# A change to a kernel

A Trainium2 kernel in Tile. Each change is traced through the code before it is run; then its result is given, and at the end why.

## The inputs

From the reference program:

~~~python
D_MODEL = 1024
BATCH = 1
SEQ = 1024
DEPTH = 1
GRID_W = 64
CTX_LEN = 256
D_MIX = D_MODEL
N_GROUPS = 4
D_GROUP = D_MIX // N_GROUPS
CONV_WIDTH = 31
FNET_HEADS = 4
FNET_HEAD_DIM = D_GROUP // FNET_HEADS
NA_HEADS = 4
NA_HEAD_DIM = D_GROUP // NA_HEADS
NA_WIN_ROWS = 8
NA_WIN_COLS = 16
NA_QBLOCK_COLS = 16
NA_KBLOCK_COLS = NA_QBLOCK_COLS + NA_WIN_COLS
SSM_GROUP_CH = 16
SSM_GROUPS = D_GROUP // SSM_GROUP_CH
SSM_STATE = 64
D_FF = 4 * D_MODEL
EPS = 1e-6
COLS_CONV = 2 * D_GROUP
COLS_FNET = D_GROUP
COLS_NA = 3 * D_GROUP
COLS_SSM = D_GROUP
IN_COLS = COLS_CONV + COLS_FNET + COLS_NA + COLS_SSM
kernel_name = "hybrid_parallel_group_dit_block"
_first_inputs = setup_inputs
_narrow_inputs = setup_inputs
~~~

The reference program's inputs, by name, type and shape:

~~~text
x: float32 [1, 1024, 1024]
c: float32 [1, 1024]
ctx: float32 [1, 256, 1024]
c_ctx: float32 [1024]
w_mod: float32 [1, 1024, 6144]
b_mod: float32 [1, 6144]
g_norm_mix: float32 [1, 1024]
w_in: float32 [1, 1024, 1792]
conv_w_dw: float32 [1, 31, 256]
conv_b_dw: float32 [1, 256]
conv_ln_g: float32 [1, 256]
conv_ln_b: float32 [1, 256]
conv_w_pw: float32 [1, 256, 256]
conv_b_pw: float32 [1, 256]
fnet_w: float32 [1, 256, 256]
fnet_b: float32 [1, 256]
na_rpb: float32 [1, 4, 15, 31]
ssm_a_re: float32 [1, 2, 16, 64]
ssm_a_im: float32 [1, 2, 16, 64]
ssm_log_dt: float32 [1, 2, 16]
ssm_b_re: float32 [1, 2, 16, 64, 16]
ssm_b_im: float32 [1, 2, 16, 64, 16]
ssm_c_re: float32 [1, 2, 16, 16, 64]
ssm_c_im: float32 [1, 2, 16, 16, 64]
ssm_d: float32 [1, 256]
ssm_w_glu: float32 [1, 256, 512]
ssm_b_glu: float32 [1, 512]
g_group: float32 [1, 1024]
w_out: float32 [1, 1024, 1024]
b_out: float32 [1, 1024]
g_norm_mlp: float32 [1, 1024]
w_ff1: float32 [1, 1024, 4096]
b_ff1: float32 [1, 4096]
w_ff2: float32 [1, 4096, 1024]
b_ff2: float32 [1, 1024]
g_final: float32 [1024]
~~~

## The kernel

This version passes the check below. Parts that the changes do not touch are left out, as marked.

~~~python
from contextlib import ExitStack
import numpy as np
import concourse.bass as bass
import concourse.tile as tile
from concourse import mybir
F32 = mybir.dt.float32
F32R = mybir.dt.float32r
I32 = mybir.dt.int32
AF = mybir.ActivationFunctionType
ALU = mybir.AluOpType
AX = mybir.AxisListType
PSUM = bass.MemoryType.PSUM
DRAM = bass.MemoryType.DRAM
P = 128
T = 1024
H = 512
TC = 256
EPS = 1e-6
# ... lines 19 to 25 stand in the diff
                  ("b_ff2", 8), ("g_group", 8), ("w_dw", 62), ("b_dw", 2),
                  ("ln_g", 2), ("ln_b", 2), ("b_pw", 2), ("b_fnet", 2), ("b_glu", 4),
                  ("ssm_d", 8), ("are", 16), ("aim", 16), ("cc", 16), ("g_final", 8), ("b_ff1", 32)):
    COLS[_name] = (_n, _w)
    _n += _w
NCOLS = _n
CST = {}
_n = 0
for _name, _w in (("ident", 128), ("bdc", 128), ("bds", 128), ("nidx", NQ), ("sel", 2), ("idk", 16),
                  ("rowm", 24), ("colm", 96)):
    CST[_name] = (_n, _w)
    _n += _w
NCST = _n
def ap(t, off, pat):
    return bass.AP(tensor=t.tensor, offset=t.offset + off, ap=[list(p) for p in pat])
def body(tc, A, out, dbg=None):
    nc = tc.nc
    V, S, G, PE, SP = nc.vector, nc.scalar, nc.gpsimd, nc.tensor, nc.sync
    dbg = dbg or {}
    X1 = 0
    SQ1 = V
    NG, NS, NM, NF, NA = False, False, True, False, True
    es = ExitStack()
    def open_pool(name, side=None, space=None, stack=None):
        kw = dict(name=name, bufs=1)
        if space is not None:
            kw["space"] = space
        if side is not None:
            kw["side"] = side
        if space is not DRAM:
            kw["reuse_waits"] = "tile"
        return (stack or es).enter_context(tc.tile_pool(**kw))
    def tap(name, src):
        if name in dbg:
            SP.dma_start(dbg[name], src)
    const = open_pool("const", "left")
    low = ExitStack()
    clow = open_pool("clow", "left", stack=low)
    wts = open_pool("wts", "left", stack=low)
    gv = open_pool("gv", "left", stack=low)
    hps = ExitStack()
    hp = open_pool("hp", "right", stack=hps)
    dram = open_pool("dram", space=DRAM)
    cur = {}
    def psum_phase(**tags):
        if cur:
            cur["stack"].close()
        cur["stack"] = ExitStack()
        cur["pool"] = open_pool("psum", space=PSUM, stack=cur["stack"])
        cur["tags"] = tags
    def ps_tile(tag, name, n=512):
        return cur["pool"].tile([P, n], F32, name=name, tag=tag, bufs=cur["tags"][tag])
    def mm_tile(name="mm"):
        return ps_tile("mm", name)
    def at_tile(name="at"):
        return ps_tile("at", name)
    def st_tile(name="st"):
        return ps_tile("st", name)
    psum_phase(mm=2, at=2, st=2, gv=1, gn=1)
    cols = clow.tile([P, NCOLS - 40], F32, name="cols")
    SP.dma_start(cols, A["cols"][:, 0:NCOLS - 40])
    colf = const.tile([P, 40], F32, name="colf")
    ident = const.tile([P, P], F32, name="ident")
    cst = clow.tile([P, NCST - P], F32, name="cst")
    def C(name, i=0, n=1):
        o, w = COLS[name]
        return cols[:, o + i:o + i + n]
    def CF(name, i=0, n=1):
        o, w = COLS[name]
        return colf[:, o - NCOLS + 40 + i:o - NCOLS + 40 + i + n]
    def K(name):
        o, w = CST[name]
        return cst[:, o - P:o - P + w]
    inv256 = clow.tile([P, P], F32, name="inv256")
    V.memset(inv256, 1.0 / 256)
    invc = const.tile([P, 2], F32, name="invc")
    V.memset(invc[:, 0:1], 1.0 / 1024)
    V.memset(invc[:, 1:2], 1.0 / 256)
    epsc = const.tile([P, 1], F32, name="epsc")
    V.memset(epsc, EPS)
# ... lines 106 to 113 left out
    S.activation(cth, cc, AF.Tanh, scale=0.5)
    V.scalar_tensor_tensor(sT[:, :, 0:2], cth.rearrange("p (k v) -> p k v", v=2), 1.0,
                           cc.rearrange("p (k v) -> p k v", v=2), ALU.add, ALU.mult)
    def gemv(pool, wm, n, place, pt=None):
        pg = (pt or st_tile)("pg")
        for k in range(8):
            q = k % 4
            PE.matmul(pg[32 * q:32 * q + 32, :n], sT[:, k, :], wm(k), start=k < 4, stop=k >= 4,
                      skip_group_check=True)
        rows = pool.tile([P, n], F32, name="gv_rows", tag="gv_rows", bufs=2)
        S.copy(rows, pg[:, :n])
# ... lines 125 to 129 left out
    def set_mod(t, k, src):
        V.tensor_scalar(mod[:, t, k, :src.shape[-1]], src, 0.5, C("b_mod", t * 8 + k), ALU.mult, ALU.add)
    def rsqrt(pool, src, n, scale=1.0):
        rt = lambda name, dt=F32: pool.tile([P, 4], dt, name=name, tag=name, bufs=2)[:, :n]
        x, f, t, g = rt("rx"), rt("rf"), rt("rt"), rt("rg", I32)
        V.tensor_scalar(x, src, scale, EPS, ALU.mult, ALU.add)
# ... lines 136 to 179 left out
        S.activation(hi, t, AF.Identity, bias=sh)
# ... lines 181 to 187 left out
    def load_w(src, lo_eng=None, name="w"):
        raw = wts.tile([P, 8, P], F32, name="wraw", tag="wraw", bufs=3)
        SP.dma_start(raw, src)
# ... lines 191 to 193 left out
        (lo_eng or G).tensor_tensor(lo, raw, hi.bitcast(F32), ALU.subtract)
        return hi, lo
    def mm3(o, pairs):
        n = len(pairs)
        for i, (sh, sl, mh, ml) in enumerate(pairs):
# ... lines 199 to 201 left out
    def split(dst_hi, dst_lo, src, lo_eng=None):
        S.activation(dst_hi, src, AF.Copy)
        (lo_eng or G).tensor_tensor(dst_lo, src, dst_hi.bitcast(F32), ALU.subtract)
    def group_norm_d(pool, g, src, dst):
        sq = [pool.tile([P, H], F32, name="gsq", tag="gsq", bufs=2) for _ in range(2)]
        for m in range(2):
            S.activation(sq[m], src[m], AF.Square)
        V.tensor_tensor(sq[0], sq[0], sq[1], ALU.add)
        rs = rstd_bc(pool, sq[0], H, 1, lambda name: ps_tile("gn", name), NG)
        for m in range(2):
            V.scalar_tensor_tensor(src[m], src[m], C("g_group", 2 * g + m), rs, ALU.mult, ALU.mult)
            SP.dma_start(dst[m], src[m])
# ... lines 214 to 232 left out
    def norm_x(hf, pb, k):
        a_, b_ = normchunk(p1, xt[hf][k], H, gsc[:, k, 0:1], mod[:, 0, k, 0:1], pb, "x", "h", hp)
        hh[hf].append(a_)
        hl[hf].append(b_)
# ... lines 237 to 245 left out
    def add_rstd(hf):
        pbs.append(sumsq(p1, xt[hf], H, (V, SQ1)[hf]))
        S.copy(pbs[hf], rstd_bc(p1, pbs[hf], H, 0, (mm_tile, at_tile)[hf], NS))
    load_x(0)
    SP.dma_start(ident, A["cst"][:, 0:P])
    for k in range(8):
# ... lines 252 to 255 left out
        gemv(p1, wm, 256, lambda b, src, k=k: set_mod(b, k, src))
        V.tensor_scalar(gsc[:, k, :], mod[:, 1, k, :], 1.0, C("g_mix", k), ALU.add, ALU.mult)
        if k < 3:
            cw[FIRST[k]] = load_w(A["w_in"][FIRST[k]], G)
# ... lines 260 to 272 left out
    def mods(n):
        for _ in range(n):
            i, rows = mod_state
            if i < MODS:
# ... lines 277 to 279 left out
                for k in range(8):
                    q = k % 4
                    PE.matmul(pg[32 * q:32 * q + 32, :], sT[:, k, :], wm[:, k, :], start=k < 4, stop=k >= 4,
                              skip_group_check=True)
            if rows is not None:
                t, k = divmod(i - 1, 8)
                c0 = 2 * P + 2 * (i - 1)
                PE.matmul(gvp[:, c0:c0 + 2], rows, K("sel"), start=True, stop=True, skip_group_check=True)
# ... lines 288 to 292 left out
            if i < MODS:
                mod_state[0], mod_state[1] = i + 1, gv.tile([P, P], F32, name="gv_rows", tag="gv_rows", bufs=2)
                S.copy(mod_state[1], pg)
    def x_steps(w, hf, done, tag="mm"):
        o = ps_tile(tag, "mm")
        for k in range(8):
            for i, (a_, b_) in enumerate(((w[0], hh), (w[0], hl), (w[1], hh))):
                PE.matmul(o, a_[:, k, :], b_[hf][k], start=k == 0 and i == 0, stop=k == 7 and i == 2)
# ... lines 301 to 309 left out
    def ev_ssm(m, hf, o):
        t = e2_tile("pS").rearrange("p (j c) -> p j c", j=8)
        S.copy(t[:, ::-1, :], o.rearrange("p (c j) -> p j c", j=8))
        S.dma_start(us_d[m * P:(m + 1) * P, :, 32 + hf * 64:96 + hf * 64], t)
    def ev_k(ti, hf, o):
        t = e2_tile("kt")
        S.copy(t, o)
        S.dma_start(k_d[(ti - 8) * P:(ti - 7) * P, TC + hf * H:TC + (hf + 1) * H], t)
    def ev_q(ti, hf, o):
        t = qt_[ti][:, hf * H:(hf + 1) * H]
        S.copy(t.rearrange("p (j r c) -> p j r c", j=4, c=16), o.rearrange("p (r j c) -> p j r c", j=4, c=16))
        S.dma_start(q_d[(ti - 6) * P:(ti - 5) * P, hf * H:(hf + 1) * H], t)
    def ev_u(ti, hf, o):
        t = e2_tile("ut")
        S.copy(t, o)
# ... lines 325 to 345 left out
    for m in range(2):
        o = c_tile(cw[12 + m])
        pC = xp.tile([P, 8, 32], F32, name="pC", tag="pC", bufs=1)
        S.copy(pC[:, ::-1, :], o[:, :TC].rearrange("p (c j) -> p j c", j=8))
        S.dma_start(us_d[m * P:(m + 1) * P, :, 0:32], pC)
    def k_ctx(ti):
        o = c_tile(cw[ti])
        kc = xp.tile([P, TC], F32, name="kc", tag="pC", bufs=1)
        S.copy(kc, o[:, :TC])
# ... lines 355 to 359 left out
    sp = open_pool("ssm", "right", stack=sset)
# ... lines 361 to 364 left out
    E_ = G
# ... lines 366 to 406 left out
    S.activation(sn, tau, AF.Sin, scale=TWO_PI)
    S.activation(s2, tau, AF.Sin, scale=PI_)
# ... lines 409 to 418 left out
    tt(mr, mr, cm, ALU.add)
    mi = pw_i[:, 1, :]
    zr, zi, iv, t0 = tn("zr"), tn("zi"), tn("iv"), tn("t0")
    tt(iv, are, are, ALU.mult)
    tt(t0, aim, aim, ALU.mult)
    tt(iv, iv, t0, ALU.add)
    V.reciprocal(iv, iv)
    tt(zr, mr, are, ALU.mult)
    tt(t0, mi, aim, ALU.mult)
    tt(zr, zr, t0, ALU.add)
    tt(zr, zr, iv, ALU.mult)
    tt(zi, mi, are, ALU.mult)
    tt(t0, mr, aim, ALU.mult)
    tt(zi, zi, t0, ALU.subtract)
    tt(zi, zi, iv, ALU.mult)
    def cmul(orr, oi, ar_, ai_, br_, bi_, shape, tg, eng, neg_i=False):
        def tmp_():
            if shape is None:
                return sp.tile([P, 2, 160], F32, name="cm", tag="ss", bufs=4).rearrange(
                    "p a b -> p (a b)")[:, :256].rearrange("p (a b) -> p a b", a=16)
            return tp.tile(shape, F32, name="cm", tag=tg, bufs=2)
        t1, t2 = tmp_(), tmp_()
        eng.tensor_tensor(t1, ai_, bi_, ALU.mult)
        eng.tensor_tensor(orr, ar_, br_, ALU.mult)
        eng.tensor_tensor(orr, orr, t1, ALU.subtract)
        eng.tensor_tensor(t2, ai_, br_, ALU.mult)
        eng.tensor_tensor(oi, ar_, bi_, ALU.mult)
        if neg_i:
            V.scalar_tensor_tensor(oi, oi, -1.0, t2, ALU.mult, ALU.subtract)
        else:
            eng.tensor_tensor(oi, oi, t2, ALU.add)
    def powstep(lo, n, base):
        bc = lambda t: t[:, base, None, :].to_broadcast([P, n, 16])
        cmul(pw_r[:, lo:lo + n, :], pw_i[:, lo:lo + n, :], bc(pw_r), bc(pw_i),
             pw_r[:, lo - base:lo - base + n, :], pw_i[:, lo - base:lo - base + n, :], [P, n, 16], f"pt{n}", E_)
    powstep(2, 1, 1)
    powstep(3, 2, 2)
    powstep(5, 4, 4)
    powstep(9, 1, 8)
    pa_r = sp.tile([P, 10, 16], F32, name="pa_r")
    pa_i = sp.tile([P, 10, 16], F32, name="pa_i")
    pb_r = sp.tile([P, 8, 16], F32, name="pb_r")
    pb_i = sp.tile([P, 8, 16], F32, name="pb_i")
    for dst, src in ((pa_r, pw_r), (pa_i, pw_i)):
        V.tensor_copy(dst[0:64], src[0:64])
        V.tensor_copy(dst[64:128], src[64:128, ::-1, :])
    for dst, src in ((pb_r, pw_r), (pb_i, pw_i)):
        V.tensor_copy(dst[0:64], src[0:64, 0:8, :])
        V.tensor_copy(dst[64:128], src[64:128, 7::-1, :])
    rho, th_h, th_l = [tn(n, sp) for n in ("rho", "thh", "thl")]
    th8 = tn("th8")
    tt(rho, Ee, Ee, ALU.mult)
    tt(rho, rho, rho, ALU.mult)
    tt(rho, rho, rho, ALU.mult)
    E_.tensor_scalar(th8, tau, 8.0, 1.0, ALU.mult, ALU.mult)
    frac(th8)
    E_.tensor_scalar(th_h, th8, 1536.0, 1536.0, ALU.add, ALU.subtract)
    tt(th_l, th8, th_h, ALU.subtract)
    bn = [sp.tile([P, 2, 160], F32, name="bn", tag="ss", bufs=4).rearrange("p a b -> p (a b)")[:, :256]
          for _ in range(2)]
    cn = sp.tile([P, 2, 256], F32, name="cn")
    for i in range(2):
        SP.dma_start(bn[i], A["bnat"][:, i, :])
    SP.dma_start(cn, A["cnat"])
    b3 = lambda t: t.rearrange("p (g m) -> p g m", g=16)
    bc16 = lambda t: t[:, :, None].to_broadcast([P, 16, 16])
    bb_r = sp.tile([P, 16, 16], F32, name="bb_r")
    bb_i = sp.tile([P, 16, 16], F32, name="bb_i")
    cmul(bb_r, bb_i, bc16(zr), bc16(zi), b3(bn[0]), b3(bn[1]), None, "ss", G)
    tst.close()
    bm = sp.tile([P, 2, 16, 32], F32, name="bm")
    G.memset(bm[:, :, :, 16:32], 0.0)
    G.tensor_copy(bm[:, 0, :, 0:16], bb_r)
    G.tensor_copy(bm[:, 1, :, 0:16], bb_i)
    GB = 2
    NB_ = 16 // GB
    fl = lambda t: t.rearrange("p g q -> p (g q)")
    v4 = lambda t: t.rearrange("p g (s m) -> p g s m", m=16)
    sp2 = open_pool("ssm2", "right", stack=sset)
    def tmp(name, w, tag):
        return sp2.tile([P, GB, w], F32, name=name, tag=tag, bufs=2)
    def tms(name, w):
        return sp.tile([P, GB, w], F32, name=name, tag="ss", bufs=4)
    cx_ = sp.tile([P, 2, GB, 240], F32, name="cx_")
    G.memset(cx_, 0.0)
    def ssm_setup(b):
        g0 = GB * b
        gs = slice(g0, g0 + GB)
        pbx = lambda t: t[:, :, gs].rearrange("p j g -> p g j")[:, :, :, None].to_broadcast([P, GB, 8, 16])
        bbx = lambda t: t[:, gs, None, :].to_broadcast([P, GB, 8, 16])
        wn = [tms(f"wn{i}", P) for i in range(2)]
        t1, t2 = tms("ws1", P), tms("ws2", P)
        G.tensor_tensor(v4(wn[0]), pbx(pb_r), bbx(bb_r), ALU.mult)
        G.tensor_tensor(v4(t1), pbx(pb_i), bbx(bb_i), ALU.mult)
        V.tensor_tensor(wn[0], wn[0], t1, ALU.subtract)
        G.tensor_tensor(v4(wn[1]), pbx(pb_r), bbx(bb_i), ALU.mult)
        G.tensor_tensor(v4(t2), pbx(pb_i), bbx(bb_r), ALU.mult)
        V.tensor_tensor(wn[1], wn[1], t2, ALU.add)
        ca = sp.tile([P, 2, GB, 160], F32, name="ca", tag="ca", bufs=3)
        pax = lambda t: t[:, :, gs].rearrange("p s g -> p g s")[:, :, :, None].to_broadcast([P, GB, 10, 16])
        cx = lambda i: b3(cn[:, i, :])[:, gs, None, :].to_broadcast([P, GB, 10, 16])
        t1, t2 = tms("cs1", 160), tms("cs2", 160)
        G.tensor_tensor(v4(ca[:, 0]), pax(pa_r), cx(0), ALU.mult)
        G.tensor_tensor(v4(t1), pax(pa_i), cx(1), ALU.mult)
        G.tensor_tensor(ca[:, 0], ca[:, 0], t1, ALU.subtract)
        G.tensor_tensor(v4(ca[:, 1]), pax(pa_r), cx(1), ALU.mult)
        G.tensor_tensor(v4(t2), pax(pa_i), cx(0), ALU.mult)
        V.scalar_tensor_tensor(ca[:, 1], ca[:, 1], -1.0, t2, ALU.mult, ALU.subtract)
        pk = st_tile("pk")
        fw, bw = slice(0, 64), slice(64, 128)
        S.copy(cx_[fw, :, :, 112:240], ca[fw, :, :, 0:128])
        S.copy(cx_[bw, :, :, 0:128], ca[bw, :, :, 32:160])
        for g in range(GB):
            for i in range(2):
                PE.matmul(pk[32 * g:32 * g + 32, 0:240], bm[:, i, g0 + g, :], cx_[:, i, g, :],
                          start=i == 0, stop=i == 1, skip_group_check=True)
        kt_ = sp.tile([32 * GB, 240], F32, name="kt_", tag="kt_", bufs=2)
        S.copy(kt_, pk[:32 * GB, :240])
        V.scalar_tensor_tensor(kt_[:, 112:128], K("idk")[:32 * GB], C("ssm_d", b)[:32 * GB],
                               kt_[:, 112:128], ALU.mult, ALU.add)
        tz = sp.tile([P, GB, P], F32, name="tz", tag="tz", bufs=3)
        for g in range(GB):
            o_ = (g0 + g) * 240
            SP.dma_start(ap(kb, o_, [[3840, 16], [1, 240]]), kt_[32 * g:32 * g + 16, :])
            SP.dma_start(tz[:, g, :], ap(kb, o_, [[16, 8], [3840, 16], [1, 128]]))
        wt = sp.tile([P, GB, 2, P], F32, name="wt", tag="wt", bufs=3)
        pt = st_tile("pt")
        for g in range(GB):
            for i in range(2):
                PE.transpose(pt[:, (2 * g + i) * P:(2 * g + i + 1) * P], wn[i][:, g, :], ident)
        S.copy(wt.rearrange("p a b c -> p (a b c)"), pt[:, :2 * GB * P])
        return ca, tz, wt
    def ssm_tables(b):
        g0 = GB * b
        ph, p2 = [sp2.tile([P, GB, NQ], F32, name=n, tag=n, bufs=1) for n in ("ph", "p2")]
        for g in range(GB):
            S.activation(ph[:, g, :], K("nidx"), AF.Copy, scale=th_h[:, g0 + g:g0 + g + 1])
        V.tensor_scalar(fl(p2), fl(ph), MAGIC, MAGIC, ALU.add, ALU.subtract)
        V.tensor_tensor(fl(ph), fl(p2), fl(ph), ALU.subtract)
        for g in range(GB):
            V.scalar_tensor_tensor(ph[:, g, :], K("nidx"), th_l[:, g0 + g:g0 + g + 1], ph[:, g, :],
                                   ALU.mult, ALU.subtract)
        V.tensor_scalar(fl(p2), fl(ph), MAGIC, MAGIC, ALU.add, ALU.subtract)
        V.tensor_tensor(fl(ph), fl(p2), fl(ph), ALU.subtract)
        snt = sp2.tile([P, GB, NQ], F32, name="snt", tag="sn", bufs=2)
        cst_ = sp2.tile([P, GB, NQ], F32, name="cst_", tag="cs_", bufs=2)
        S.activation(fl(snt), fl(ph), AF.Sin, scale=-TWO_PI)
        S.activation(fl(p2), fl(ph), AF.Sin, scale=PI_)
        S.activation(fl(cst_), fl(p2), AF.Square)
        V.tensor_scalar(fl(cst_), fl(cst_), -2.0, 1.0, ALU.mult, ALU.add)
        return snt, cst_
    def ssm_main(b, ca, tz, wt, snt, cst_):
        g0 = GB * b
        U = sp2.tile([P, GB, 192], F32, name="U", tag="U", bufs=2)
        for g in range(GB):
            SP.dma_start(U[:, g, 0:160], ap(us_d, (GB * b + g) * 16 * 1280, [[160, 8], [1280, 16], [1, 160]]))
        G.tensor_copy(U[:, :, 160:192], U[:, :, 0:32])
        Ss = sp2.tile([P, 2, GB, NQ], F32, name="Ss", tag="Ss", bufs=2)
        for g in range(GB):
            ps = at_tile("ps")
# ... lines 579 to 585 stand in the diff
        V.tensor_tensor(fl(r1), s_r, fl(cst_), ALU.mult)
        G.tensor_tensor(fl(r2), s_i, fl(snt), ALU.mult)
        V.tensor_tensor(fl(r3), s_i, fl(cst_), ALU.mult)
        G.tensor_tensor(fl(r4), s_r, fl(snt), ALU.mult)
        V.tensor_tensor(fl(r1), fl(r1), fl(r2), ALU.add)
# ... lines 591 to 600 stand in the diff
        G.tensor_tensor(h2_, Ss[:, 1, :, xs], snt[:, :, xs], ALU.mult)
        V.tensor_tensor(h3, Ss[:, 1, :, xs], cst_[:, :, xs], ALU.mult)
        G.tensor_tensor(h4, Ss[:, 0, :, xs], snt[:, :, xs], ALU.mult)
        V.tensor_tensor(h1, h1, h2_, ALU.subtract)
        V.tensor_tensor(h3, h3, h4, ALU.add)
        py = at_tile("py")
# ... lines 607 to 614 stand in the diff
            S.dma_start(ap(ys_d, (GB * b + g) * 16 * 1024, [[128, 8], [1024, 16], [1, 128]]), yt[:, g, :])
    ready = [ssm_setup(0) + ssm_tables(0)]
    for b in range(NB_):
        if b + 1 < NB_:
            ready.append(ssm_setup(b + 1) + ssm_tables(b + 1))
        ssm_main(b, *ready[b])
    tap("ys", ys_d)
    sset.close()
    mods(1)
    cw[9] = load_w(A["w_in"][9])
    for hf in range(2):
        ev_k(9, hf, x_tile(cw[9], hf))
    k_ctx(9)
    mods(0)
    for ti in (4, 5):
        w = load_w(A["w_in"][ti])
        for hf in range(2):
            ev_u(ti, hf, x_tile(w, hf))
            mods(2)
    wv = []
    for q in range(2):
        wv.append(load_w(A["w_v"][q]))
    wv = [[t.rearrange("p a b -> p (a b)").rearrange("p (k c) -> p k c", c=256) for t in w] for w in wv]
    for tb in range(10):
        o = mm_tile()
        pairs = []
        for k in range(8):
            if tb < 8:
                hf, b = divmod(tb, 4)
                a_, b_ = hh[hf][k][:, b * P:(b + 1) * P], hl[hf][k][:, b * P:(b + 1) * P]
            else:
                b = tb - 8
                a_, b_ = ch[k][:, b * P:(b + 1) * P], cl[k][:, b * P:(b + 1) * P]
            pairs.append((a_, b_, wv[k // 4][0][:, k % 4, :], wv[k // 4][1][:, k % 4, :]))
        mm3(o[:, :256], pairs)
        vt = xp.tile([P, 256], F32, name="vt", tag="vt", bufs=1)
        S.copy(vt, o[:, :256])
        if tb < 8:
            S.dma_start(v_d[tb * P:(tb + 1) * P, :], vt)
        else:
            S.dma_start(vc_d[(tb - 8) * P:(tb - 7) * P, :], vt)
    tap("v", v_d)
    cts.close()
    cs = ExitStack()
    cp = open_pool("conv", "left", stack=cs)
    vs = []
    for m in range(2):
        v = cp.tile([P, T + 30], F32, name=f"cv{m}")
        V.memset(v[:, 0:15], 0.0)
        V.memset(v[:, T + 15:T + 30], 0.0)
        vs.append(v)
    wdw = cp.tile([P, 62], F32, name="wdw")
    V.tensor_scalar(wdw, C("w_dw", 0, 62), 0.5, None, ALU.mult)
    def conv_in(m):
        w = load_w(A["w_in"][2 + m])
        gth = [cp.tile([P, H], F32, name="cth", tag="csq", bufs=2) for _ in range(2)]
        for hf in range(2):
            S.activation(gth[hf], x_tile(w, hf), AF.Tanh, scale=0.5)
        w = load_w(A["w_in"][m])
        for hf in range(2):
            V.scalar_tensor_tensor(vs[m][:, 15 + hf * H:15 + (hf + 1) * H], gth[hf], 1.0, x_tile(w, hf),
                                   ALU.add, ALU.mult)
    sh = open_pool("shared", "left", stack=cs)
    ka = open_pool("keys", "left", stack=cs)
    gl = ExitStack()
    gp = open_pool("glu", "left", stack=gl)
    q4 = lambda name, dt=F32: sh.tile([P, T], dt, name=name, tag="q4", bufs=9)
    norms = []
    conv_in(0)
    h2 = lambda t: t.rearrange("p (m c) -> p m c", m=2)
    gr = h2(q4("gr"))
    SP.dma_start(gr, A["w_glu"])
    gh, glo = h2(q4("gh", F32R)), h2(q4("glo", F32R))
    split(gh, glo, gr)
    bg = gp.tile([P, 4], F32, name="bg")
    V.tensor_scalar(bg, C("b_glu", 0, 4), 0.5, None, ALU.mult)
    yv = ap(ys_d, 0, [[T, P], [P * T, 2], [1, T]])
    for hf in range(2):
        sl = slice(hf * H, (hf + 1) * H)
        ysb = h2(q4("ysb"))
# ... lines 695 to 698 left out
        for m in range(2):
            og, oa = st_tile("og"), at_tile("oa")
            for o, c in ((og, 2 + m), (oa, m)):
                cs_ = slice(c * P, (c + 1) * P)
# ... lines 703 to 731 left out
    for m in range(2):
# ... lines 733 to 738 left out
        G.tensor_tensor(uo[m][:, 1:H], ut[m][:, 1:H], ut[m][:, T - 1:H:-1], ALU.subtract)
# ... lines 740 to 742 left out
    S.copy(z5, pz5[0:1, :256])
    Z = []
    for par in range(2):
        z = q4("Z").rearrange("p (q t c) -> p q t c", q=2, t=2)
        for q in range(2):
            pz = (at_tile, st_tile)[q]("pz")
            ts_ = slice(256 * q + par, 256 * q + 256, 2)
            for m in range(2):
                for i, (u, t) in enumerate(((ue, K("bdc")), (uo, K("bds")))):
                    PE.matmul(pz[:, i * 256 + m * P:i * 256 + (m + 1) * P], u[m][:, ts_], t, start=True, stop=True)
            S.copy(z[:, q].rearrange("p a b -> p (a b)"), pz)
        Z.append(z)
    fh, fl_, ws = [], [], []
    for m in range(2):
        ms = slice(m * P, (m + 1) * P)
        pp, pq = at_tile("pp"), st_tile("pq")
        for par in range(2):
            o = pp[:, 256 * par:256 * par + 256]
            for q in range(2):
                PE.matmul(o, Z[par][:, q, 0, ms], dft[0][:, 2 * par + q, :], start=q == 0, stop=par == 1 and q == 1,
                          skip_group_check=True)
            if par == 0:
                PE.matmul(o, z5[:, ms], altr[:, 0:256], start=False, stop=True, skip_group_check=True)
        for par in range(2):
            o = pq[:, 256 * par:256 * par + 255 + par]
            for q in range(2):
                PE.matmul(o, Z[par][:, q, 1, ms], dft[1][:, 2 * par + q, 0:255 + par], start=q == 0, stop=q == 1,
                          skip_group_check=True)
        for q in range(2):
            PE.matmul(pq[:, 255:256], Z[0][:, q, 0, ms], dft[1][:, q, 255:256], start=q == 0, stop=False,
                      skip_group_check=True)
        PE.matmul(pq[:, 255:256], z5[:, ms], altr[:, 256:257], start=False, stop=True, skip_group_check=True)
        ws.append((pp, pq))
    for m in range(2):
        pp, pq = ws[m]
        ws[m] = w = q4("ab")
        S.copy(w[:, 0:H], pp)
        S.copy(w[:, H:T], pq)
    for m in range(2):
        w = ws[m]
        a_, b_ = gp.tile([P, H], F32, name="fa", tag="gsq", bufs=2), gp.tile([P, H], F32, name="fb", tag="gsq", bufs=2)
        V.tensor_tensor(a_[:, 0:256], w[:, 0:256], w[:, 256:512], ALU.add)
        V.tensor_tensor(a_[:, 256:512], w[:, 0:256], w[:, 256:512], ALU.subtract)
        G.tensor_tensor(b_[:, 0:256], w[:, 512:768], w[:, 768:1024], ALU.add)
        V.tensor_tensor(b_[:, 256:512], w[:, 512:768], w[:, 768:1024], ALU.subtract)
        f = q4("ff")
        V.tensor_copy(f[:, 0:1], a_[:, 0:1])
        V.tensor_tensor(f[:, 1:256], a_[:, 1:256], b_[:, 0:255], ALU.subtract)
        V.tensor_copy(f[:, 256:257], b_[:, 511:512])
        V.tensor_tensor(f[:, 511:256:-1], a_[:, 257:512], b_[:, 256:511], ALU.add)
        V.tensor_copy(f[:, 512:513], a_[:, 256:257])
        G.tensor_tensor(f[:, 513:768], a_[:, 257:512], b_[:, 256:511], ALU.subtract)
        V.tensor_copy(f[:, 768:769], b_[:, 255:256])
        V.tensor_tensor(f[:, T - 1:768:-1], a_[:, 1:256], b_[:, 0:255], ALU.add)
# ... lines 797 to 801 left out
    for hf in range(2):
        sl = slice(hf * H, (hf + 1) * H)
        yf = q4("yf").rearrange("p (m c) -> p m c", m=2)
        for m in range(2):
            ms = slice(m * P, (m + 1) * P)
# ... lines 807 to 825 left out
    for jc in range(3):
        bts.append(ka.tile([P, 1024], F32, name=f"bt{jc}"))
        G.memset(bts[jc][:, 384:640], 0.0)
# ... lines 829 to 846 left out
        S.activation(qs, qr, AF.Copy, scale=-0.125)
# ... lines 848 to 855 left out
    def bias(n):
# ... lines 857 to 860 left out
        G.tensor_tensor(t, K("colm")[:, None, jc * 32:(jc + 1) * 32].to_broadcast([P, 12, 32]),
                        windows[n // 4][:, :, b0:b0 + 32], ALU.subtract)
        G.tensor_tensor(t, t, K("rowm")[:, rh * 12:rh * 12 + 12, None].to_broadcast([P, 12, 32]), ALU.add)
# ... lines 864 to 875 left out
    def tap_steps(m, hf):
# ... lines 877 to 883 left out
        S.activation(pacc, x(0), AF.Copy, scale=w(0))
        V.tensor_scalar(acc, x(NP_TAPS), w(NP_TAPS), C("b_dw", m), ALU.mult, ALU.add)
        done = 1
        for n, k in enumerate(range(NP_TAPS + 1, 31)):
            if done < NP_TAPS and done * (30 - NP_TAPS) <= n * NP_TAPS:
                t = cp.tile([P, H], F32, name="ptmp", tag="csq", bufs=2)
                S.activation(t, x(done), AF.Copy, scale=w(done))
                G.tensor_tensor(pacc, pacc, t, ALU.add)
# ... lines 892 to 909 left out
    psum_phase(S=2, T=1, mm=1, ch=1)
# ... lines 911 to 947 left out
    def w_steps(g, hf):
        for q in range(2):
# ... lines 950 to 955 left out
            for kk in range(4):
                k = 4 * q + kk
                o = spare.pop(0) if spare else mm_tile()
                for c in range(2):
                    hi, lo = gt_[g, hf, c]
                    for i, (a_, b_) in enumerate(((wh, hi), (wh, lo), (wl, hi))):
                        PE.matmul(o, a_[:, 2 * kk + c, :], b_, start=c == 0 and i == 0, stop=c == 1 and i == 2)
# ... lines 963 to 994 left out
    def ln_steps(hf):
        sl = slice(hf * H, (hf + 1) * H)
# ... lines 997 to 1001 left out
        PE.matmul(mu, inv256, sm, start=True, stop=True)
# ... lines 1003 to 1023 left out
        for m in range(2):
            o = ch_tile("cpw")
            ms = slice(m * P, (m + 1) * P)
# ... lines 1027 to 1070 left out
    def scores(n):
# ... lines 1072 to 1079 left out
        xk = slice(3 * TC * rh, 3 * TC * rh + TC)
        s_ = ps_tile("S", "p_s", 1024)[:, 128 + side * 128:768 + side * 128]
# ... lines 1082 to 1085 left out
        PE.matmul(sl_, q_, kv(kh), start=True, stop=False, skip_group_check=True)
        PE.matmul(sl_, q_, kv(kl), start=False, stop=True, skip_group_check=True)
        PE.matmul(sx, q_, kh[:, xk], start=True, stop=False, skip_group_check=True)
        PE.matmul(sx, q_, kl[:, xk], start=False, stop=True, skip_group_check=True)
# ... lines 1090 to 1092 left out
        S.activation(pr_, pr_, AF.Exp, scale=-1.0, bias=st_[:, j:j + 1], accum_out=st_[:, 4 + j:5 + j])
# ... lines 1094 to 1100 left out
    def transposes(n):
# ... lines 1102 to 1105 left out
        S.copy(ptt, pT[:, :640])
        state["t", n] = ptt
    def values(n):
# ... lines 1109 to 1111 left out
        for i in range(5):
            ii = i if hd % 2 == 0 else (i - 2) % 5
            rv = vw[:, ii, h_:h_ + 64] if ii < 3 else vcx[:, ii - 3, hd * 64:hd * 64 + 64]
            PE.matmul(po[:, j * 64:j * 64 + 64], ptt[:, i * P:(i + 1) * P], rv,
                      start=i == 0, stop=i == 4, skip_group_check=True)
# ... lines 1117 to 1131 left out
    def mod_steps():
        for i in range(mod_state[0], 32, 2):
# ... lines 1134 to 1140 left out
            for q in range(2):
                for k in range(8):
                    c = k % 4
                    PE.matmul(pg[32 * c:32 * c + 32, q * P:(q + 1) * P], sT[:, k, :], wm[q][:, k, :], start=k < 4,
                              stop=k >= 4, skip_group_check=True)
            for q in range(2):
                rows.append(gv.tile([P, P], F32, name="gv_rows", tag="gv_rows", bufs=2))
                S.copy(rows[q], pg[:, q * P:(q + 1) * P])
# ... lines 1149 to 1163 left out
    for c, at in enumerate((LN0, LN1, NA0, MOD)):
# ... lines 1165 to 1216 left out
        two = [ps_tile("S", "oh", 1024) for _ in range(2)]
# ... lines 1218 to 1271 left out
    ES, EP = V, G
# ... lines 1273 to 1275 left out
    def w_split(a):
# ... lines 1277 to 1279 left out
        G.tensor_tensor(lo, a, hi.bitcast(F32), ALU.subtract)
# ... lines 1281 to 1289 left out
    def mm3w(o, w, i, m, start, stop):
        for j, (a_, m_) in enumerate(((w[0], m[0]), (w[0], m[1]), (w[1], m[0]))):
            PE.matmul(o, a_[:, i, :], m_, start=start and j == 0, stop=stop and j == 2, skip_group_check=True)
    def f_tile():
        return fin.tile([P, H], F32, name="ft", tag="ft", bufs=4)
    def act(t, f, src=None):
        S.activation(t, t if src is None else src, AF.Relu, bias=CF("b_ff1", f))
# ... lines 1297 to 1351 left out
    class Pieces:
# ... lines 1353 to 1356 left out
        def add(self, key, mm, post=None):
            self.seq.append((key, mm, post))
        def emit(self, ahead):
            keys = list(dict.fromkeys(k for k, _, _ in self.seq))
            at = {}
            for i, (k, _, _) in enumerate(self.seq):
                at.setdefault(k, i)
            for i, (k, mm, post) in enumerate(self.seq):
# ... lines 1365 to 1368 left out
                for d, fn in enumerate(post or ()):
# ... lines 1370 to 1379 left out
    def q_pieces(u):
# ... lines 1381 to 1414 left out
        def new(i, bank_):
            ts[i] = f_tile()
            S.copy(ts[i], bank_)
        def more(i, bank_, also=None):
# ... lines 1419 to 1513 left out
    with tc.manual_schedule(engines={mybir.EngineType.PE}):
# ... lines 1515 to 1527 left out
        bank = [at_tile("cv") for _ in range(4)]
# ... lines 1529 to 1531 left out
        after = es.enter_context(ExitStack())
# ... lines 1533 to 1535 left out
        c3 = combine(G, lambda k: wf.tile([P, 4, P], F32, name="ws", tag="ws", bufs=1).rearrange("p a b -> p (a b)"), ((b22, ALU.subtract, b12),), cb_t)
# ... lines 1537 to 1554 left out
    def final(hf, c0, n, acc):
        pb = rstd_bc(last, acc, n, 0, at_tile, NF)
        rb = last.tile([P, H], F32, name="rb", tag="rb", bufs=2)[:, :n]
        S.copy(rb, pb[:, :n])
        for k in range(8):
# ... lines 1560 to 1562 left out
            else:
                S.activation(x, x, AF.Copy, scale=CF("g_final", k))
                G.tensor_tensor(x, x, rb, ALU.mult)
# ... lines 1566 to 1568 left out
    for p in range(4):
        if p > 1:
            raw2_load(4 * NU2 - 4 + p)
        w = [t1_t().rearrange("p (a b) -> p a b", a=4) for _ in range(2)]
        split(*w, raw2[4 * NU2 - 4 + p][:, 0:4])
        ws.append(w)
    todo = []
    for hf, c0, n in SEGS:
        acc = last.tile([P, H], F32, name="acc", tag="sqa", bufs=2)[:, :n]
        for k in range(8):
            ff2(mm_tile("f2"), k, hf, ws[k // 2], units[NU2 - 1], c0, n)
            x = X[hf][k][:, c0:c0 + n]
            if k == 0:
                S.activation(acc, x, AF.Square)
            else:
                sq = last.tile([P, H], F32, name="sq", tag="nt", bufs=3)[:, :n]
                S.activation(sq, x, AF.Square)
                V.tensor_tensor(acc, acc, sq, ALU.add)
        if todo:
            final(*todo.pop())
        todo.append((hf, c0, n, acc))
    final(*todo.pop())
    cur["stack"].close()
    es.close()
def _colv(v):
    return np.ascontiguousarray(v.reshape(-1, P).T)
def ssm_d(d):
    o = np.zeros((2, 2, 32, 8), np.float32)
    o[:, :, :16] = d.reshape(8, 2, 16).transpose(1, 2, 0)
    return o.reshape(P, 8)
def prep(inp):
    a = {k: np.asarray(v) for k, v in inp.items()}
    A = {}
    fm = lambda v: v.reshape(8, P, -1).transpose(1, 0, 2)
    A["xT"] = fm(a["x"][0].T)
    A["ctxT"] = fm(a["ctx"][0].T)
    wm = a["w_mod"][0].reshape(8, P, 6, 8, P)
    A["wmodA"] = wm[:, :, 0:2].transpose(3, 1, 0, 2, 4).reshape(8, P, 8, 256)
    A["wmodB"] = wm[:, :, 2:6].transpose(2, 3, 1, 0, 4).reshape(32, P, 8, P)
    tl = lambda w: w.reshape(8, P, -1, P).transpose(2, 1, 0, 3)
    A["w_outk"] = tl(a["w_out"][0])
    A["w_in"] = tl(a["w_in"][0])
    A["w_v"] = a["w_in"][0][:, 10 * P:12 * P].reshape(2, 4, P, 256).transpose(0, 2, 1, 3).reshape(2, P, 8, P)
    A["w_out"] = a["w_out"][0].reshape(4, 2, P, 2, 4, P).transpose(0, 3, 2, 4, 1, 5).reshape(8, P, 8, P)
    A["w_ff1"] = tl(a["w_ff1"][0])
    A["w_ff2"] = a["w_ff2"][0].reshape(16, 2, P, 4, 2, P).transpose(0, 3, 2, 4, 1, 5).reshape(16, 4, P, 4, P)
    two = lambda w: w.reshape(2, P, -1).transpose(1, 0, 2)
    A["w_pw"] = two(a["conv_w_pw"][0])
    A["w_fnet"] = two(a["fnet_w"][0])
    A["w_glu"] = two(a["ssm_w_glu"][0])
    dp = lambda v: v.transpose(0, 2, 1).reshape(P, 16)
    cols = {
        "b_mod": _colv(a["b_mod"][0]), "g_mix": _colv(a["g_norm_mix"][0]), "g_mlp": _colv(a["g_norm_mlp"][0]),
        "g_final": _colv(a["g_final"]), "b_out": _colv(a["b_out"][0]), "b_ff1": _colv(a["b_ff1"][0]),
        "b_ff2": _colv(a["b_ff2"][0]), "g_group": _colv(a["g_group"][0]),
        "w_dw": a["conv_w_dw"][0].T.reshape(2, P, 31).transpose(1, 0, 2).reshape(P, 62),
        "b_dw": _colv(a["conv_b_dw"][0]), "ln_g": _colv(a["conv_ln_g"][0]), "ln_b": _colv(a["conv_ln_b"][0]),
        "b_pw": _colv(a["conv_b_pw"][0]), "b_fnet": _colv(a["fnet_b"][0]), "b_glu": _colv(a["ssm_b_glu"][0]),
        "ssm_d": ssm_d(a["ssm_d"][0]),
        "are": dp(a["ssm_a_re"][0]), "aim": dp(a["ssm_a_im"][0]),
        "cc": np.stack([_colv(a["c"][0]), _colv(a["c_ctx"])], axis=2).reshape(P, 16),
    }
    A["cols"] = np.concatenate([cols[n] for n in COLS], axis=1)
    A["log_dt"] = a["ssm_log_dt"][0]
    bn = lambda v: v[0].transpose(0, 2, 1, 3).reshape(P, 256)
    cn = lambda v: v[0].transpose(0, 3, 1, 2).reshape(P, 256)
    A["bnat"] = np.stack([bn(a["ssm_b_re"]), bn(a["ssm_b_im"])], axis=1)
    A["cnat"] = np.stack([cn(a["ssm_c_re"]), cn(a["ssm_c_im"])], axis=1)
    rp = np.pad(a["na_rpb"][0], ((0, 0), (4, 4), (16, 17)))
    A["rpb"] = np.stack([rp[:, 7 - r:23 - r, 15 - c:63 - c] for r in range(8) for c in range(16)], axis=1)
    A = {k: np.ascontiguousarray(v, dtype=np.float32) for k, v in A.items()}
    A.update(shape_constants())
    return A
def shape_constants():
    c = {}
    k = np.arange(64)
    ang = 2 * np.pi * ((k[:, None] * k[None, :]) % 64) / 64
    bd = np.zeros((2, P, P))
    for i in range(2):
        s = slice(64 * i, 64 * i + 64)
# ... lines 1649 to 1656 stand in the diff
            sel[32 * q + v, v] = 1
    idk = np.zeros((P, 16))
    for q in range(4):
        idk[32 * q:32 * q + 16] = np.eye(16)
    rowm = np.full((8, 16, 2, 12), 1e30)
    colm = np.full((8, 16, 3, 32), 1e30)
    for rh in range(2):
        for r in range(8):
            r0 = min(max(8 * rh + r - 4, 0), 8) - 4 * rh
            rowm[r, :, rh, r0:r0 + 8] = 0
    for jc, (q0, kc0) in enumerate(((0, 0), (16, 8), (48, 32))):
        for cq in range(16):
            c0 = min(max(q0 + cq - 8, 0), 48) - kc0
            colm[:, cq, jc, c0:c0 + 16] = 0
    c["cst"] = np.concatenate([np.eye(P), bd[0], bd[1], nidx, sel, idk, rowm.reshape(P, 24), colm.reshape(P, 96)], axis=1)
    d = np.zeros((4, 2, P, 256))
    tk = np.arange(256).reshape(2, P, 1)
    for i in range(2):
        n = 2 * tk + i
        d[i] = np.cos(2 * np.pi * (n * np.arange(256) % 1024) / 1024)
        d[2 + i] = np.sin(2 * np.pi * (n * np.arange(1, 257) % 1024) / 1024)
    d[2, :, :, 255] = np.cos(np.pi * (tk[:, :, 0] % 2))
    c["dft"] = d.transpose(2, 0, 1, 3).reshape(P, 8, 256)
    c["alt"] = (1 - 2 * (np.arange(257) % 2))[None, :]
    return {k: np.ascontiguousarray(v, dtype=np.float32) for k, v in c.items()}
def kernel(**inputs):
    import concourse.bacc as bacc
    from concourse.bass_utils import run_bass_kernel_spmd
    A = prep(inputs)
    nc = bacc.Bacc("TRN2", target_bir_lowering=False, num_devices=1)
    aps = {k: nc.dram_tensor("in_" + k, v.shape, F32, kind="ExternalInput").ap() for k, v in A.items()}
    out = nc.dram_tensor("out_0", (P, 8, T), F32, kind="ExternalOutput").ap()
    with tile.TileContext(nc, schedule_with_timeline_sim=True) as tc:
        body(tc, aps, out)
    r = run_bass_kernel_spmd(nc, [{"in_" + k: v for k, v in A.items()}], core_ids=[0])
    o = np.asarray(r.results[0]["out_0"])
    return np.ascontiguousarray(o.transpose(2, 1, 0).reshape(1, T, 1024))
~~~

## The check

Each version is built for the chip and then run in the instruction-level simulator with its race detector on. The run must end, and the outputs must be finite and agree with the reference within bounds. A version can fail by a data race, a semaphore race, a deadlock, NaN or inf, wrong values, a read of memory that it has not written, or a refusal by the build. The simulator fills memory that was never written with NaN and refuses most reads of bytes that still belong to an earlier tile. Tile gives a tile its slot at its first write; tiles of one tag take their slots in the order in which the code first writes them, while other ready work may be reordered; a deadlock over slots is found when the kernel is built.

## Change 1, to the kernel above

~~~diff
--- before.py
+++ after.py
@@ -19,7 +19,7 @@
 MAGIC = 12582912.0
 TWO_PI = 6.2831845
 PI_ = 3.14159225
-NQ = 190
+NQ = 159
 COLS = {}
 _n = 0
 for _name, _w in (("b_mod", 48), ("g_mix", 8), ("g_mlp", 8), ("b_out", 8),
@@ -579,7 +579,8 @@
             for i in range(2):
                 for d in range(2):
                     PE.matmul(ps[64 * d:64 * d + 64, i * NQ:(i + 1) * NQ], wt[:, g, i, 64 * d:64 * d + 64],
-                              U[:, g, 2 * d:2 * d + NQ], start=True, stop=True, skip_group_check=True)
+                              U[:, g, 191:191 - NQ:-1] if d else U[:, g, 0:NQ], start=True, stop=True,
+                              skip_group_check=True)
             S.copy(Ss[:, :, g, :], ps[:, :2 * NQ].rearrange("p (i q) -> p i q", i=2))
         s_r, s_i = fl(Ss[:, 0]), fl(Ss[:, 1])
         r1, r2, r3, r4 = [tmp(f"ro{i}", NQ, t) for i, t in enumerate(("ra", "rc", "rb", "rc"))]
@@ -591,10 +592,8 @@
         V.tensor_tensor(fl(r3), fl(r3), fl(r4), ALU.subtract)
         for i, src in ((0, r1), (1, r3)):
             for g in range(GB):
-                f_, b_ = slice(0, 64), slice(64, 128)
                 r_ = rho[:, g0 + g:g0 + g + 1].to_broadcast([P, NQ])
-                V.tensor_tensor_scan(Ss[f_, i, g, :], r_[f_], src[f_, g, :], 0.0, ALU.mult, ALU.add)
-                V.tensor_tensor_scan(Ss[b_, i, g, ::-1], r_[b_], src[b_, g, ::-1], 0.0, ALU.mult, ALU.add)
+                V.tensor_tensor_scan(Ss[:, i, g, :], r_, src[:, g, :], 0.0, ALU.mult, ALU.add)
         xs = slice(31, 159)
         h1, h2_, h3, h4 = [tmp(f"hr{i}", P, t) for i, t in enumerate(("ra", "rc", "rb", "rc"))]
         V.tensor_tensor(h1, Ss[:, 0, :, xs], cst_[:, :, xs], ALU.mult)
@@ -607,8 +606,9 @@
         for g in range(GB):
             o = py[:, g * P:(g + 1) * P]
             PE.matmul(o, tz[:, g, :], U[:, g, 32:160], start=True, stop=False)
-            PE.matmul(o, ca[:, 0, g, 16:144], h1[:, g, :], start=False, stop=False)
-            PE.matmul(o, ca[:, 1, g, 16:144], h3[:, g, :], start=False, stop=True)
+            for d, (p_, c_) in enumerate(((slice(0, 64), slice(None)), (slice(64, 128), slice(None, None, -1)))):
+                for i, h in enumerate((h1, h3)):
+                    PE.matmul(o, ca[p_, i, g, 16:144], h[p_, g, c_], start=False, stop=d == 1 and i == 1)
         yt = tmp("yt", P, "yt")
         S.copy(fl(yt), py[:, :GB * P])
         for g in range(GB):
@@ -1649,8 +1649,7 @@
         bd[0, s, s] = np.cos(ang) / 256
         bd[1, s, s] = np.sin(ang) / 256
     nidx = np.zeros((P, NQ))
-    nidx[:64] = np.arange(NQ)
-    nidx[64:] = NQ - 1 - np.arange(NQ)
+    nidx[:] = np.arange(NQ)
     sel = np.zeros((P, 2))
     for q in range(4):
         for v in range(2):
~~~

### Trace

1. The hunks, in order.
- Hunk 1: `NQ` goes from 190 to 159. It sets the width of `nidx` in `CST`, of `ph`, `p2`, `snt`, `cst_`, `Ss`, `r1..r4`, and the columns used in the PSUM tile `ps` (tag `at`).
- Hunk 2: the moving operand of the `ps` matmuls becomes `U[:, g, 0:NQ]` for d=0 and `U[:, g, 191:191 - NQ:-1]` for d=1.
- Hunk 3: two half-partition scans become one scan over 128 partitions, forward along the free dimension.
- Hunk 4: the two K=128 matmuls into `py` (tag `at`) become four K=64 matmuls, on partitions 0:64 and 64:128; the second pair reads `h[64:128, g, ::-1]`.
- Hunk 5: `nidx` is `arange(NQ)` on all partitions.

2. Hunks 1 and 5, sizes. `ps[:, :2 * NQ]` is 318 fp32 columns, inside the 512 of one bank. `xs = slice(31, 159)` needs last index 158, and `NQ` = 159 gives indices 0..158, so it just fits. `tmp` tags `ra`, `rc`, `rb` hold `[P, 2, 159]` and `[P, 2, 128]`, and the tiles of width `NQ` shrink. `CST` offsets and `shape_constants` both derive from `NQ`, so the host table and `K()` agree. Whether the left-out lines use `NQ` is not shown.

3. Hunk 2, what `U` holds. `SP.dma_start(U[:, g, 0:160], ...)` writes 0..159: context in 0..31, latent in 32..159. `G.tensor_copy(U[:, :, 160:192], U[:, :, 0:32])` writes 160..191. Is the reversed slice in bounds? `191:32:-1` names 191 down to 33, which is 159 elements, all written. d=0 reads 0..158. The outputs are `ps[0:64, 0:159]`, `ps[64:128, 0:159]`, `ps[0:64, 159:318]` and `ps[64:128, 159:318]`. Each has `start=True, stop=True`, so nothing accumulates, and `S.copy` reads 318 columns that were all written. The old code read `U[160:192]` for d=1 too, so the matmul's dependence on the GpSimd copy is the same tracked one. The moving operand with step −1 is a new form on TensorE. An access pattern carries an element step per later dimension, and dim 0 still steps one row. On a negative step for a moving operand, the Trainium skill does not say, so that question stays open as a possible refusal.

4. Values of the backward half, old against new. Old: column q held `U[2+q]`, q=0..189, scanned from q=189 downward, with phase index 189−q. So `U[u]` had phase 191−u, and the scan began at `U[191]`. New: column q' holds `U[191−q']` with phase q' = 191−u, and the forward scan begins at q'=0, which is `U[191]`. The phase and scan order match. First q'=0 is u=191, middle q'=80 is u=111, last q'=158 is u=33. The old columns u=2..32 came after u=33 in the scan and were never read by `xs`.

5. Forward half. Old q=0..189 and new q=0..158 have the same `nidx` values and the same data, and the columns above 158 were unused. The values are unchanged.

6. Readout index. Old: output column c used `h[c]` = state at q=31+c, which for the backward half is u=33+c. New: `h[j]` = state at q'=31+j, u=160−j, and the reversed read gives j=127−c, so u=33+c. For c=0, j=127, q'=158, u=33. For c=64, j=63, q'=94, u=97. For c=127, j=0, q'=31, u=160. All three equal the old mapping. `cst_[:, :, xs]` is indexed by the same q', so the de-rotation phase is also right. The arithmetic of the change is consistent.

7. Hunk 3. `Ss[:, i, g, :]`, `r_` and `src[:, g, :]` all start at partition 0, so both SBUF inputs are in one quadrant. `src` is `r1` or `r3`, fully written by the preceding `tensor_tensor` lines. The removed scans were VectorE work whose waits Tile derives again for the merged one, which writes the same bytes of `Ss`.

8. Hunk 4, operands. `ca[0:64, i, g, 16:144]` with `h[0:64, g, :]`, then `ca[64:128, ...]` with `h[64:128, g, ::-1]`. Both operands of each matmul start on the same partition, 0 or 64, so the row position of the tile is 0 for d=0 and 64 for d=1. The output `o` is `py[:, g*128:(g+1)*128]` on all 128 partitions. Flags for one g: K=128 `start=True`, then four with `start=False`, with `stop` only at d=1, i=1. For g=1 the `start=True` clears the bank's bits after g=0 is complete, and the data of columns 0..127 stays. As a sequence in program order, the sum is correct.

9. Hunk 4, neighbours on TensorE. The order for g=0 is: full array, rows 0..63 (`h1`), rows 0..63 (`h3`), rows 64..127 (`h1`), rows 64..127 (`h3`). The third and fourth matmuls are different row tiles of one tiling mode, and both write `py` columns 0..127 on all four quadrants of one bank. Can they overlap? The Trainium skill, "TensorE: Matmul & The Clock Gate", states that matmuls start and end in program order, but that matmuls on distinct row groups run concurrently, a few ns apart. Order of completion therefore does not keep them apart in time. The Trainium skill, "PSUM — Partial Sum Buffer", states that different row tiles cannot access one bank at the same time, that software must synchronise them, and that such a pair raised the collision error at four or more fp32 columns. Here each writes 128.

10. Does a printed line separate them? Both are TensorE instructions on the single tile `py`, and Tile gives two TensorE instructions queue order only. The inputs `h1` and `h3` are already needed by the d=0 pair, so the d=1 pair has no later producer to wait on. The loop has no second PSUM tile and no manual dependency. The pair is unordered on the bank at b=0, g=0, and again for every g and every b up to 7.

11. The earlier `ps` matmuls differ only in output partitions 0:64 and 64:128 with K=128. These are column tiles on different quadrants, which may share a bank. Tag counts for `at` (bufs=2) are unchanged: two `ps` tiles and one `py` per b, each released by its `S.copy`.

12. Weighing. Indices, phases and bounds agree with the old code, so wrong values, NaN and unwritten reads are not expected. The bank conflict between the row tile at partition 0 and the row tile at partition 64 in `py` stands in the printed code on every trip. A refusal at build would come earlier, either for the negative step on the moving operand or for this same pair of row tiles, but no printed line establishes it. The forecast is a data race in the form of a PSUM bank conflict at the first `py` group of `ssm_main(0)`.

Verdict before the run: it fails with a data race (chance of passing: 30 in 100).

### Result

The version failed with a data race.

~~~text
PsumBankConflict: PSUM bank conflict (core 0): PE WRITE(py_1310) and the earlier PE WRITE(py_1310) both use PSUM bank 4, partitions 0-31, and nothing orders them: the earlier instruction is PE instruction #462 and engine PE is only synchronized with PE instructions through #451. PSUM collision: two Tensor Engine matmuls from different row tiles (stationary operands at SBUF partitions 0 and 64, tiling mode 64x128) write the same PSUM bank quadrant (partitions 0-127 and 0-127) without ordering. The PE array runs different row tiles of one tiling mode concurrently; on trn2 this is NRT error 1004 (PSUM_COLLISION) at 4 or more fp32 columns per matmul and silently wrong sums at 1-2 columns.
Prior Instruction I-1313 :  PE Matmult wait:S[DVE_49]>=196 out=[dt.float32@py_1310_set:[[512, 128], [1, 128]]] in=[dt.float32@hr2_1302_set:[[256, 64], [1, 128]], dt.float32@ca_1165_set+336:[[640, 64], [1, 128]]] start_tensor_calc=False stop_tensor_calc=False tile_size=(64, 128) tile_position=(0, 0) 
Current Instruction I-1314 :  PE Matmult out=[dt.float32@py_1310_set:[[512, 128], [1, 128]]] in=[dt.float32@hr0_1300_set+16511:[[256, 64], [-1, 128]], dt.float32@ca_1165_set+40976:[[640, 64], [1, 128]]] start_tensor_calc=False stop_tensor_calc=False tile_size=(64, 128) tile_position=(64, 0) 
~~~

## Trying a fix

Steps 9 and 10 found it: PE #462, I-1313 (`h3`, rows at 0), and I-1314 (`h1`, rows at 64) both write `py_1310` in bank 4, with PE synchronized only through #451. A second `at` tile gives the d=1 pair its own bank; VectorE adds it afterwards.

~~~diff
--- before.py
+++ after.py
@@ -603,5 +603,5 @@
         V.tensor_tensor(h1, h1, h2_, ALU.subtract)
         V.tensor_tensor(h3, h3, h4, ALU.add)
-        py = at_tile("py")
+        py, pyb = at_tile("py"), at_tile("pyb")
         for g in range(GB):
             o = py[:, g * P:(g + 1) * P]
@@ -609,7 +609,9 @@
             for d, (p_, c_) in enumerate(((slice(0, 64), slice(None)), (slice(64, 128), slice(None, None, -1)))):
                 for i, h in enumerate((h1, h3)):
-                    PE.matmul(o, ca[p_, i, g, 16:144], h[p_, g, c_], start=False, stop=d == 1 and i == 1)
+                    PE.matmul((o, pyb[:, g * P:(g + 1) * P])[d], ca[p_, i, g, 16:144], h[p_, g, c_],
+                              start=d == 1 and i == 0, stop=i == 1)
         yt = tmp("yt", P, "yt")
         S.copy(fl(yt), py[:, :GB * P])
+        V.tensor_tensor(fl(yt), fl(yt), pyb[:, :GB * P], ALU.add)
         for g in range(GB):
             S.dma_start(ap(ys_d, (GB * b + g) * 16 * 1024, [[128, 8], [1024, 16], [1, 128]]), yt[:, g, :])
~~~

Rows at 0 now write only `py` and rows at 64 only `pyb`, two live tiles in different banks. Tag `at` has two slots: both are free once the two `ps` copies end, and the next `ps` waits for the evacuations, so no deadlock is expected. The added VectorE line has one PSUM input. A conflict between a full-array matmul and a row tile in `py` remains the main risk, but that order already ran before I-1314. Chance of passing: 86 in 100.

The patched version passed the check.

The run confirms that the two row tiles in separate PSUM tiles no longer collide, though the patched version was not run on a chip. The patch cures the fault and keeps the single scan and the K=64 split. It gives up accumulation in one PSUM tile: `pyb` takes a fourth `at` tile per `b`, and VectorE adds it. "That order already ran" covers a full-array matmul before a row tile; in `py` the reverse order first ran here.

## Why change 1 failed

The deciding rule is in the message and in the Trainium skill, "PSUM — Partial Sum Buffer": two row tiles of one tiling mode must not write one bank and quadrant unless software orders them. Before the change every matmul into `py` spanned all 128 rows, so no row tiles existed there. A chip would be harmed: the skill page reports error 1004 at 4 or more fp32 columns, and here there are 128.

The trace in hindsight. Steps 9 and 10 decided it, and they hold: the third and fourth matmuls of step 9's list are the pair in the message. The doubt of steps 3 and 12 about the negative step is settled for the build and the simulator, since the patched version keeps both `U[:, g, 191:191 - NQ:-1]` and the reversed `h[p_, g, c_]` and passes. Step 12 also allowed for a refusal of the row-tile pair at build; the build let the pair through, and the race detector reported it. The pass also bears out the index arithmetic of steps 4 to 6, and step 2's open question about left-out uses of `NQ` brought no failure.

To carry over. When matmuls take operands that start at different SBUF partitions, as after splitting a K=128 matmul, check whether two from different row tiles of one tiling mode write the same PSUM bank and quadrant with nothing but the TensorE queue order between them, since that order does not separate them.
